# Transformer layer: RWKV and sparse attention mixers, then a mixture-of-experts feed-forward

A Trainium2 kernel in Tile, and a series of changes to it. Each change is traced through the code, then its result is given.

The kernel mixes 512 tokens through RWKV and sparse-attention branches, writes the summed residual into `x1`, normalises it, and routes tokens to 32 experts in 16 pairs with 64 slots per expert. One-hot tiles `G` place tokens into slots; `slot_sums` uses them to find each pair's row indices and weights, `gather_rows` fetches rows from `xn_d`, and `turn` transposes them into `xe`. Each pass of the pair loop runs two matmul halves into `hs`, an activation, a third matmul, and `scatter` calls that add the split result `yh`, `yl` back into `x1`; in every pass but the last, the scatter of the second column half is left to the next pass. `residual(n)` scales one column half of `x1` in place by `ALPHA` and the rows of `gb1` before expert sums reach it, and `overflow` handles experts with more than 64 tokens. Tile derives the semaphores from the tile accesses, and the slots of each tag, such as the three PSUM banks of tag `w` and the single slot of tag `G`, bound what can be in flight.

## The inputs

The reference program's inputs, by name, type and shape:

~~~text
x: float32 [1, 512, 1024]
rel_bias: float32 [32, 8]
w_in: float32 [1, 1024, 5144]
shift_mu: float32 [1, 1792]
rw_w0: float32 [1, 512]
rw_w2: float32 [1, 64, 512]
rw_a0: float32 [1, 512]
rw_a2: float32 [1, 64, 512]
rw_g2: float32 [1, 128, 512]
rw_kk: float32 [1, 512]
rw_ka: float32 [1, 512]
rw_rk: float32 [1, 8, 64]
rw_ln_g: float32 [1, 512]
rw_ln_b: float32 [1, 512]
cmp_pe_k: float32 [1, 32, 64]
cmp_w1_k: float32 [1, 2048, 128]
cmp_w2_k: float32 [1, 128, 64]
cmp_pe_v: float32 [1, 32, 64]
cmp_w1_v: float32 [1, 2048, 128]
cmp_w2_v: float32 [1, 128, 64]
w_up_rwkv: float32 [1, 512, 1024]
w_up_nsa: float32 [1, 512, 1024]
w_out: float32 [1, 1024, 1024]
ln1_g: float32 [1, 1024]
ln1_b: float32 [1, 1024]
router_group_w: float32 [1, 1024, 4]
router_group_b: float32 [1, 4]
router_expert_w: float32 [1, 1024, 32]
router_expert_b: float32 [1, 32]
exp_w1: float32 [1, 32, 1024, 512]
exp_w3: float32 [1, 32, 1024, 512]
exp_w2: float32 [1, 32, 512, 1024]
ln2_g: float32 [1, 1024]
ln2_b: float32 [1, 1024]
~~~

## The kernel

This version passes the check below. Parts that the changes do not touch are left out, as marked.

~~~python
import math
from contextlib import ExitStack, nullcontext
import numpy as np
import concourse.bass as bass
import concourse.tile as tile
from concourse import mybir
from concourse._compat import with_exitstack
F32 = mybir.dt.float32
F32R = mybir.dt.float32r
BF16 = mybir.dt.bfloat16
I32 = mybir.dt.int32
AF = mybir.ActivationFunctionType
ALU = mybir.AluOpType
AX = mybir.AxisListType
PSUM = bass.MemoryType.PSUM
DRAM = bass.MemoryType.DRAM
S = 512
D = 1024
NT = S // 128
KD = D // 128
CH = 64
NCH = S // CH
DECAY_C = math.exp(-0.5)
NEG = -1e30
ALPHA = 2.0 ** 0.25
LN_EPS = 1e-5
GN_EPS = 64e-5
T2, T4, T2N = 9, 7, 7
LAT = 2.5
QLAT = 9.0
HOP = 0.8
NZ = 5
LAG = 1.3
NWARM, EARLY, WOFF, FINE = 2, 7, 2, 9
PAIRS, PQ, LF0, LASTF, SC = 11, 2, 2, 1, 2
LASTC, HALFAT = 256, 6
T5_STARTS = [16, 21, 27, 35, 46, 59, 77, 99, 128, 166, 216, 280, 363, 470, 609]
def _const_layout():
    lay, off = {}, 0
    for n, w in (("ident", 128), ("iota64", 64), ("rev32", 32), ("slot", 4), ("tok", 4), ("ones64", 128), ("ones2", 2), ("ma", 64),
                 ("mr", 64), ("lvl", 2 * 64), ("m16", 64), ("eye16", 256), ("rowm", 4), ("t5", 640), ("tri", 128)):
        lay[n] = (off, w)
        off += w
    return lay, off
CL, CW = _const_layout()
CM, CF = CL["ones64"][0], CL["t5"][0]
def _consts():
    c = np.zeros((128, CW), np.float32)
    def put(n, a):
        o, w = CL[n]
        c[:a.shape[0], o:o + w] = a
# ... lines 52 to 80 left out
    def __init__(self, nc, outs):
        self.nc, self.outs = nc, outs or {}
    def __call__(self, name, dst_fn, src):
        if name in self.outs:
            self.nc.sync.dma_start(dst_fn(self.outs[name]), src)
class PEQueue:
    def __init__(self, nc):
        self.e, self.us = nc.tensor, 0.0
    def matmul(self, out, lhsT, rhs, **kw):
        n = 1
        for s in rhs.shape[1:]:
            n *= s
        self.us += max(n, 256) / 2400 if rhs.dtype == F32R else max(4 * n, 128) / 2400
        return self.e.matmul(out, lhsT, rhs, **kw)
    def transpose(self, out, in_, idn):
        self.us += 0.11
        return self.e.transpose(out, in_, idn)
def run_streams(gens, pe):
    END = object()
# ... lines 100 to 123 left out
def trunk_kernel(ctx, tc, I, cst, out, dbg_outs=None, stop=None):
# ... lines 125 to 129 left out
    constm = ctx.enter_context(tc.tile_pool(name="constm", bufs=1))
    csm = constm.tile([128, CM], F32, name="csm")
    nc.scalar.dma_start(csm[:, 0:128], cst[:, 0:128])
    keep = ctx.enter_context(tc.tile_pool(name="keep", bufs=1))
    frs = ctx.enter_context(ExitStack())
    wp = ctx.enter_context(tc.tile_pool(name="wp", bufs=1))
    ws = wp.tile([128, 4, 1024], F32, name="ws", tag="wu")
    wps = ctx.enter_context(ExitStack())
    wq = wps.enter_context(tc.tile_pool(name="wq", bufs=1))
    mix = ctx.enter_context(ExitStack())
    const = mix.enter_context(tc.tile_pool(name="const", bufs=1))
    csf = const.tile([128, CF - CM], F32, name="csf")
    def C(n):
        o, w = CL[n]
        return csm[:, o:o + w] if o < CM else csf[:, o - CM:o - CM + w]
    ident = C("ident")
    epsln = constm.tile([128, 2], F32, name="epsln")
    nc.gpsimd.memset(epsln[:, 0:1], LN_EPS)
    nc.gpsimd.memset(epsln[:, 1:2], GN_EPS)
    scr = ctx.enter_context(tc.tile_pool(name="dram", bufs=1, space=DRAM))
    yT = keep.tile([128, 2, 4, S], F32, name="yT", tag="k0")
    yrT, ynT = yT[:, 0], yT[:, 1]
    pst = ctx.enter_context(ExitStack())
    ps = pst.enter_context(tc.tile_pool(name="ps", bufs=1, space=PSUM))
    def bank(tag="w"):
        return ps.tile([128, 512], F32, name="ps_" + tag, tag=tag, bufs={"w": 3, "a": 2}.get(tag, 1))
    def bank_a():
        return bank("a")
    rw = mix.enter_context(tc.tile_pool(name="rw", bufs=1))
    nst = ctx.enter_context(ExitStack())
    ns = nst.enter_context(tc.tile_pool(name="ns", bufs=1))
    xh = keep.tile([128, KD, S], F32R, name="xh", tag="k1")
    xl = keep.tile([128, KD, S], F32R, name="xl", tag="k2")
    xin = []
    for t in range(NT):
        xt = rw.tile([128, D], F32, name="xin", tag="t4", bufs=T4)
        nc.sync.dma_start(xt, x2[t * 128:(t + 1) * 128])
        xin.append(xt)
    prow = const.tile([42, 128], F32, name="prow")
    PR = {}
# ... lines 170 to 178 left out
    prm = const.tile([128, 42], F32, name="prm")
    omm = const.tile([128, 14], F32, name="omm")
    def pr(n, j):
        return prm[:, PR[n] + j:PR[n] + j + 1]
    loads = []
    def load_split(pieces, raw3=None, eng=None, hi_eng=nc.scalar.copy):
        raw = wq.tile([128, 1024], F32, name="wraw", tag="wraw", bufs=2)
        loads.append(0)
        n = (len(loads) + WOFF) % 3
        hi, lo = (ws[:, 2 * n + m].bitcast(F32R) if n < 2 else wq.tile([128, 1024], F32R, name="w%d" % m, tag="w%d" % m) for m in range(2))
# ... lines 189 to 194 left out
    def kview(t, w):
        return t[:, :KD * w].rearrange("p (k c) -> p k c", k=KD)
    def zload(c0, w=128, **engs):
        return load_split([(lambda t: kview(t, w), w_in[:, c0:c0 + w].rearrange("(k p) c -> p k c", p=128))], KD * w, **engs)
    warm = rw.tile([128, 1], F32, name="warm")
# ... lines 200 to 213 left out
    lora = const.tile([128, 512], F32, name="lora")
    nc.sync.dma_start(lora[0:64], I["rw_w2"][0])
    nc.sync.dma_start(lora[64:128], I["rw_a2"][0])
    g2 = const.tile([128, 512], F32, name="g2")
    nc.sync.dma_start(g2, I["rw_g2"][0])
    def parameters():
        p = bank()
        pe.transpose(p[:, 0:42], prow, ident[:42, :42])
        nc.scalar.copy(prm, p[:, 0:42])
        nc.gpsimd.tensor_scalar(omm, prm[:, 0:14], -1.0, 1.0, op0=ALU.mult, op1=ALU.add)
# ... lines 224 to 232 left out
    def drain(g):
        for _ in g:
            pass
# ... lines 236 to 249 left out
    def shifted(p, blk, z):
        nc.scalar.activation(z, p, AF.Copy, scale=omm[:, blk:blk + 1])
        nc.vector.scalar_tensor_tensor(z[:, 1:], p[:, :S - 1], prm[:, blk:blk + 1], z[:, 1:],
                                       op0=ALU.mult, op1=ALU.add)
        return z
# ... lines 255 to 267 left out
    def need(*keys):
        while not set(keys) <= done:
            yield None
    def T2t(name):
        return rw.tile([128, S], F32, name=name, tag="t2", bufs=T2)
    def T4t(name, *shape):
        return rw.tile([128] + list(shape), F32, name=name, tag="t4", bufs=T4)
    def c3(t):
        return t.rearrange("p (c t) -> p c t", t=CH)
    def c4(t):
        return t.rearrange("p (m e t) -> p m e t", e=2, t=CH)
    def parts(c):
        b = 64 * (c % 2)
        return slice(b, b + 64), slice(64 - b, 128 - b)
    HS = (slice(0, 64), slice(64, 128))
    zwa = rw.tile([128, S], F32, name="zwa")
    sgl = rw.tile([128, S], F32, name="sgl")
    sts = [rw.tile([128, 128], F32, name="st%d" % i) for i in range(2)]
    for t in sts:
        nc.gpsimd.memset(t, 0.0)
    vpad = rw.tile([128, CH + S], F32, name="vpad")
    nc.gpsimd.memset(vpad[:, 0:CH], 0.0)
    PC = rw.tile([128, 2, NCH], F32, name="PC")
    one = rw.tile([128, CH], F32, name="one")
    nc.gpsimd.memset(one, 1.0)
    def post_wa(p):
        shifted(p, 12, zwa)
        nc.scalar.activation(zwa[0:64], zwa[0:64], AF.Tanh)
    def post_g(p):
        shifted(p, 13, sgl)
        nc.scalar.activation(sgl, sgl, AF.Sigmoid)
    def post_rkv(n, blk):
        def f(p):
            zt[n] = shifted(p, blk, vpad[:, CH:] if n == "v" else rw.tile([128, S], F32, name="z" + n, tag="z" + n, bufs=1))
        return f
# ... lines 303 to 311 left out
    def rwkv_a(j, R):
# ... lines 313 to 329 left out
        P = rw.tile([128, NCH, CH + 1], F32, name="P", tag="P", bufs=1)
# ... lines 331 to 339 left out
        rn = rw.tile([128, 8], F32, name="rn", tag="rn", bufs=1)
# ... lines 341 to 353 left out
        AR = T4t("AR", 4, 4, CH)
# ... lines 355 to 365 left out
        BK = T4t("BK", 4, 4, CH)
# ... lines 367 to 374 left out
        QA = rw.tile([128, 2, NCH, CH], F32, name="QA", tag="QA", bufs=1)
        QR = T4t("QR", 2, NCH, CH)
# ... lines 377 to 392 left out
        d16 = rw.tile([128, 8, 16], F32, name="d16", tag="d16", bufs=1)
        nc.vector.tensor_reduce(d16, dg.rearrange("p q (k c) -> p q c k", c=16), axis=AX.X, op=ALU.add)
        s1 = scr.tile([8, 128, 16], F32, name="s1", tag="s1", bufs=2)
        nc.sync.dma_start(s1.rearrange("q p c -> p q c"), d16)
        Dm = rw.tile([64, 16, 16], F32, name="Dm", tag="d1k", bufs=1)
        nc.sync.dma_start(Dm.rearrange("p r c -> p (r c)"), s1.rearrange("q (a r) c -> (q a) (r c)", r=16))
        X = rw.tile([64, 2, 16, 16], F32, name="X16", tag="X16", bufs=1)
        nc.gpsimd.tensor_copy(X[:, 0], C("eye16")[0:64].rearrange("p (r c) -> p r c", c=16))
        tm = rw.tile([64, 16, 16], F32, name="tm16", tag="tm16", bufs=1)
# ... lines 402 to 411 left out
        BN = BKc
# ... lines 413 to 423 left out
        s2 = scr.tile([2, 64, 256], F32, name="s2", tag="s2", bufs=2)
        nc.sync.dma_start(s2.rearrange("w p x -> p w x"), X.rearrange("p w r c -> p w (r c)"))
        X2c = rw.tile([128, 16, 16], F32, name="x2c", tag="d1k", bufs=1)
        nc.sync.dma_start(X2c, s2.rearrange("w (q a) (r c) -> (a r) (w q) c", a=8, c=16))
        T = T2t("T").rearrange("p (q t) -> p q t", t=CH)
        TT = T2t("TT").rearrange("p (q t) -> p q t", t=CH)
# ... lines 430 to 437 left out
        UV = T4t("UV", NCH, 128)
        LV = T2t("LV").rearrange("p (m h t) -> p m h t", h=2, t=CH)
# ... lines 440 to 461 left out
        def lm(i):
            return C("lvl")[:, None, 64 * i:64 * i + 64].to_broadcast([128, 8, CH])
        def b8(p):
            return p.rearrange("p (q t) -> p q t", t=CH)
        Z = T2t("Z").rearrange("p (q t) -> p q t", t=CH)
# ... lines 467 to 487 left out
    def rwkv_b(j, R):
# ... lines 489 to 492 left out
        for c in range(NCH):
# ... lines 494 to 496 left out
            if c:
                pe.matmul(rp[:, 0:128], ARc[:, c, :], st, start=True, stop=True)
                rh = rw.tile([128, 2, CH], F32, name="rh", tag="rh", bufs=2)
# ... lines 500 to 509 left out
            if c < NCH - 1:
# ... lines 511 to 521 left out
                if c < NCH - 2:
                    sP = rw.tile([128, 128], F32, name="sP", tag="sP", bufs=2)
# ... lines 524 to 530 left out
        mu = rw.tile([128, 8], F32, name="gnm", tag="gnm", bufs=2)
# ... lines 532 to 537 left out
        va = rw.tile([128, 8], F32, name="gnv", tag="gnm", bufs=2)
# ... lines 539 to 558 left out
    rrow_d = scr.tile([8, 640], F32, name="rrow_d")
    rrep_d = [scr.tile([128, 2, 640], F32, name="rrep%d" % j) for j in range(4)]
    def t2n(name, *shape):
        return ns.tile([128] + list(shape), F32, name=name, tag="t2n", bufs=T2N)
    def repeat(j):
        nc.sync.dma_start(rrep_d[j], rrow_d[j::4][None].to_broadcast([128, 2, 640]))
    def strip(j):
        t = ns.tile([128, 2, S], F32, name="strip", tag="strip", bufs=2)
        r = rrep_d[j]
        nc.sync.dma_start(t, bass.AP(tensor=r.tensor, offset=r.offset + 127, ap=[[1279, 128], [640, 2], [1, S]]))
        return t
    def split2(p, name, dup, scale=1.0, W=S):
        lo = ns.tile([128, W], F32R, name=name + "l", tag=name + "l", bufs=1)
        st = [ns.tile([128, W], F32R, name=name + "h%d" % g, tag=name + "h%d" % g, bufs=1) for g in range(2)]
# ... lines 573 to 579 left out
    def post_copy(key, tag, rows, w, func=AF.Copy):
        def f(p):
            zt[key] = ns.tile([128, w], F32, name="zn", tag=tag, bufs=1)
            nc.scalar.activation(zt[key][:rows], p[:rows], func)
        return f
    def post_zc(n, tag):
        def f(p):
            zt["zc" + n] = ns.tile([128, 2, 256], F32, name="zc", tag=tag, bufs=1)
            nc.scalar.copy(zt["zc" + n], p.rearrange("p (i e) -> p e i", e=2))
        return f
    def post_k(n):
        def f(p):
            zt["k%d" % n] = split2(p, "k%d" % n, True)
        return f
    def post_q(p):
        zt["q"] = split2(p, "q", False, scale=0.125)[0]
# ... lines 596 to 599 left out
        def qload(j=j):
            return load_split([(lambda t, g=g: kview(t, 128)[:, :, HS[g]],
                                w_in[:, 1792 + 256 * g + 64 * j:1792 + 256 * g + 64 * j + 64].rearrange("(k p) c -> p k c", p=128))
                               for g in range(2)])
# ... lines 604 to 608 left out
    def nsa():
        t5 = ns.tile([33, 640], F32, name="t5c", tag="strip", bufs=2)
        rb = ns.tile([33, 8], F32, name="rb")
# ... lines 612 to 614 left out
        rrow = ns.tile([8, 640], F32, name="rrow", tag="strip", bufs=2)
# ... lines 616 to 622 left out
        for n in "kv":
# ... lines 624 to 633 left out
            pe0 = ns.tile([16, 128], F32, name="pe0", tag="pe0", bufs=1)
            nc.gpsimd.dma_start(pe0, I["cmp_pe_" + n][0].rearrange("(a e) d -> a (e d)", e=2))
            w2 = ns.tile([128, 64], F32, name="cw2", tag="cw2", bufs=1)
            nc.gpsimd.dma_start(w2, I["cmp_w2_" + n][0])
            w1 = []
            for hf in range(2):
                t = ns.tile([128, KD, 128], F32, name="cw1", tag="strip", bufs=2)
# ... lines 641 to 645 left out
            pe2 = ns.tile([128, 16], F32, name="pe2", tag="pe2", bufs=1)
            nc.vector.tensor_copy(pe2, p[:, 0:16])
            XAs = []
            for hf in range(2):
                XA = t2n("XA", 8, 2, 32)
# ... lines 651 to 664 left out
            hid = ns.tile([128, 2, 32], F32, name="hid", tag="hid", bufs=1)
# ... lines 666 to 668 left out
            if n == "k":
                for g in range(2):
                    pe.matmul(p[HS[g], 0:32], w2, hid[:, g, :], start=True, stop=True)
                kcT = ns.tile([128, 32], F32, name="kcT")
                nc.vector.tensor_copy(kcT, p[:, 0:32])
                kch, kcl = split2(p[:, 0:32], "kc", True, W=32)
            else:
                for g in range(2):
                    pe.matmul(p[32 * g:32 * g + 32, 0:64], hid[:, g, :], w2, start=True, stop=True)
                vc = ns.tile([64, 64], F32, name="vc")
# ... lines 679 to 681 left out
        V = []
# ... lines 683 to 687 left out
        gs = ns.tile([128, 4, 24], F32, name="gs")
        nc.vector.tensor_copy(gs, p[:, 0:96].rearrange("p (i h) -> p i h", i=4))
        done.add("gs")
        def values(n):
# ... lines 692 to 696 left out
            t = ns.tile([128, 4, 128], F32, name="V%d" % n)
# ... lines 698 to 702 left out
        def cmp_scores(j, R):
# ... lines 704 to 719 left out
            m = ns.tile([128, 2, 4], F32, name="cm", tag="cm", bufs=2)
# ... lines 721 to 732 left out
        def cmp_transpose(j, R, Pc):
            p = bank()
            for i in range(4):
                pe.transpose(p[0:64, 128 * i:128 * i + 128], Pc[:, i].rearrange("p g c -> p (g c)"), ident)
            PcT = t2n("PcT", S)
            nc.scalar.copy(PcT[0:64], p[0:64])
            return PcT
        def cmp_pv(j, R, PcT):
            R["o"] = bank("o")
            for g in range(2):
                gp = slice(32 * g, 32 * g + 32)
                pe.matmul(R["o"][HS[g], :], vc[gp, :], PcT[gp, :], start=True, stop=False, tile_position=(32 * g, 64 * g))
        def scores(j, R, br, i):
# ... lines 746 to 757 left out
            for g, p in enumerate(ps2):
                pt = t2n("pt", S)
                sm = ns.tile([128, 2], F32, name="sm", tag="sm", bufs=6)
# ... lines 761 to 787 left out
        def pv(j, R, tps, br, i):
            for kb in range(i + 1):
                for g in range(2):
                    pe.matmul(R["o"][HS[g], 128 * i:128 * i + 128], V[br][:, kb, HS[g]], tps[g][:, kb, :], start=False,
                              stop=br == 1 and i == 3 and kb == 3)
            if (br, i) == (1, 3):
                nc.scalar.copy(ynT[:, j, :], R["o"])
                dbg("y_nsaT", lambda o: o[128 * j:128 * j + 128], ynT[:, j, :])
        units = []
        for j in range(4):
            R = {}
# ... lines 799 to 803 left out
            def score():
                j, R, f, _, _, a = units[s]
                res[s] = yield from f(j, R, *a)
                yield 0.0
# ... lines 808 to 820 left out
        st = yst.enter_context(tc.tile_pool(name="yn", bufs=1))
        zt["ynh"] = st.tile([128, 4, S], F32R, name="ynh")
        zt["ynl"] = st.tile([128, 4, S], F32R, name="ynl")
# ... lines 824 to 827 left out
        zt["keep2"] = ctx.enter_context(tc.tile_pool(name="keep2", bufs=1, side="right"))
        zt["tn"] = zt["keep2"].tile([128, KD, S], F32, name="tn", tag="k3")
        done.add("yn")
    yst = ctx.enter_context(ExitStack())
    zg_d = scr.tile([KD, 128, S], F32, name="zg_d")
    def post_gate_rw(m):
        def f(p):
            t = const.tile([128, S], F32, name="zg", tag="zg", bufs=1)
            nc.scalar.copy(t, p)
            nc.sync.dma_start(zg_d[m], t)
        return f
    def post_gate_n(m):
        def f(p):
            zt["sg"] = zt["st"].tile([128, S], F32, name="sg", tag="sg", bufs=2)
            nc.scalar.activation(zt["sg"], p, AF.Sigmoid)
        return f
    def up_block(m):
        def load():
            return load_split([(lambda t, g=g: t[64 * g:64 * g + 64, 0:512].rearrange("p (k c) -> p k c", k=4),
                                I["w_up_nsa"][0][256 * g:256 * g + 256, 128 * m:128 * m + 128].rearrange("(k p) c -> p k c", p=64))
                               for g in range(2)], 512)
        def run(wt):
            p = bank()
            yield from mm3(p, lambda k: wt[0][:, 128 * k:128 * k + 128], lambda k: wt[1][:, 128 * k:128 * k + 128],
                           lambda k: zt["ynh"][:, k], lambda k: zt["ynl"][:, k], kd=4)
            nc.vector.tensor_mul(zt["tn"][:, m], zt["sg"], p)
        return ("up", m), {"yn"}, load, run
# ... lines 855 to 859 left out
    def pools_up():
        yst.close()
        mix.close()
        mp = zt["mp"] = ctx.enter_context(tc.tile_pool(name="mp", bufs=1, side="right"))
        zt["mh"] = mp.tile([128, KD, S], F32R, name="mh")
        zt["ml"] = mp.tile([128, KD, S], F32R, name="ml")
        m2 = m2st.enter_context(tc.tile_pool(name="m2", bufs=1))
        zt["yrh"] = m2.tile([128, 4, S], F32R, name="yrh")
        zt["yrl"] = m2.tile([128, 4, S], F32R, name="yrl")
# ... lines 869 to 871 left out
        xp = zt["xp"] = ctx.enter_context(tc.tile_pool(name="xp", bufs=1, side="right"))
        zt["x1"] = xp.tile([128, NT, D], F32, name="x1", tag="x1")
        zt["lnst"] = xp.tile([128, NT, 2, 6], F32, name="lnst")
        zt["ring"] = [ctx.enter_context(tc.tile_pool(name="ring" + n, bufs=1, side="right")) for n in "ab"]
        zt["m2"] = m2
    def merge_block(m):
        def load():
            return load_split([(lambda t: t[:, 0:512].rearrange("p (k c) -> p k c", k=4),
                                I["w_up_rwkv"][0][:, 128 * m:128 * m + 128].rearrange("(k p) c -> p k c", p=128))], 512, nc.vector)
# ... lines 881 to 900 left out
    def merged_parts(m):
        nc.scalar.copy(zt["mh"][:, m], zg[m])
        nc.vector.tensor_sub(zt["ml"][:, m], zg[m], zt["mh"][:, m].bitcast(F32))
    def gate(m):
        t = zt["m2"].tile([128, S], F32, name="zg2", tag="zg2", bufs=4)
        nc.sync.dma_start(t, zg_d[m])
        return t
    def wo_src(c, kh):
        return I["w_out"][0][512 * kh:512 * kh + 512, 256 * c:256 * c + 256].rearrange("(k p) c -> p k c", p=128)
    def wo_mm(p, hi, lo, kh, t):
        ts = slice(128 * t, 128 * t + 128)
        for k in range(4):
            n = 0
            for a, b in ((zt["mh"], hi), (zt["mh"], lo), (zt["ml"], hi)):
                pe.matmul(p, a[:, 4 * kh + k, ts], b[:, 256 * k:256 * k + 256], start=kh + k + n == 0,
                          stop=kh == 1 and k == 3 and n == 2)
                n += 1
    def out_block(c, kh):
        def load():
            return load_split([(lambda t: t.rearrange("p (k c) -> p k c", k=4), wo_src(c, kh))], eng=nc.vector)
        def run(wt):
            if (c, kh) == (0, 0):
                merged_parts(7)
                zt["po"] = [bank(t) for t in "aaru"]
                nc.sync.dma_start(zt["x1"], x2.rearrange("(t p) d -> p t d", p=128))
            if (c, kh) == (2, 0):
                zt["po2"] = [bank(t) for t in "wwwo"]
            for t in range(NT):
                wo_mm(zt["po2" if c == 2 else "po"][t][:, 256 * (c % 2):256 * (c % 2) + 256], wt[0], wt[1], kh, t)
            if (c, kh) == (1, 1):
                for t in range(NT):
                    xs = zt["x1"][:, t, 0:512]
                    nc.vector.scalar_tensor_tensor(xs, xs, ALPHA, zt["po"][t], op0=ALU.mult, op1=ALU.add)
                    nc.vector.bn_stats(zt["lnst"][:, t, 0], xs)
# ... lines 935 to 940 left out
    def usrc(n, e):
        return (W1, W3, W2)[n][e].rearrange("(p k) f -> p k f", k=4 if n == 2 else KD)
    def unit(shape, dt=F32):
        pool, tag = slots[0]
        pool = zt.get(pool, pool) if isinstance(pool, str) else pool
        slots.append(slots.pop(0))
        return pool.tile(shape, dt, name="wu", tag=tag)
    def ushape(k):
        return [128, 4, 1024] if k[0] == 2 else [128, KD, 512]
    def prefetch(n):
        for _ in range(n):
            if todo:
                k = todo.pop(0)
                units[k] = unit(ushape(k))
                nc.sync.dma_start(units[k], usrc(*k))
    def quarter(k, q):
        m = ushape(k)[1] // 4
        nc.sync.dma_start(units[k][:, m * q:m * q + m], usrc(*k)[:, m * q:m * q + m])
    def into(t, n=0):
        k = todo.pop(n)
        units[k] = t.rearrange("p k f -> p (k f)").rearrange("p (k f) -> p k f", k=ushape(k)[1])
        return k
    def prefetch_into(ts):
        half = begun[:]
        ks = [begun.pop() if begun else into(t) for t in ts]
        slots.extend(slots[:2])
        del slots[:2]
        for q in range(4):
            for k in ks:
                if k not in half or q < 2:
                    quarter(k, q)
    def prefetch_pair():
        ks = [todo.pop(0), todo.pop(0)]
        m = min(len(todo) // 2, 2)
        if ks[0][0] < 2:
            q = (PQ, PQ, 4)[m]
            pieces = [(k, k + q, 0, 512) for k in range(0, KD, q)]
        else:
            q = [(LF0, 0, 512), (LASTF, 512, 1024 - LASTC), (LASTF, 1024 - LASTC, 1024)] if not m else [(4, 0, 512), (4, 512, 1024)]
            pieces = [(f, f + n, c0, c1) for n, c0, c1 in q for f in range(0, 4, n)]
        for k in ks:
# ... lines 982 to 997 left out
    def first_half():
        half = zt["half"] = hst.enter_context(tc.tile_pool(name="half", bufs=1)).tile([128, 4, 512], F32, name="half")
        nc.sync.dma_start(half, usrc(*order[0])[:, 4:])
        begun.append(into(units[order[0]], todo.index(order[EARLY + 3])))
        for q in (2, 3):
            quarter(begun[0], q)
# ... lines 1004 to 1006 left out
    def early():
        next(el, None)
# ... lines 1009 to 1011 left out
    def chain(f):
        for j in range(4):
            yield from f(j, Rs[j])
# ... lines 1015 to 1019 left out
    m2st.close()
    x1, lnst = zt["x1"], zt["lnst"]
    pers = ctx.enter_context(tc.tile_pool(name="pers", bufs=1, side="right"))
    lnx = frs.enter_context(tc.tile_pool(name="lnx", bufs=1, side="right"))
    def sm(name, *shape, dt=F32):
        return pers.tile([128] + list(shape), dt, name=name, bufs=1)
    V_ = nc.vector
    wr = lnx.tile([128, KD, 36], F32, name="wr")
    nc.sync.dma_start(wr[:, :, 0:4], I["router_group_w"][0].rearrange("(k p) g -> p k g", p=128))
    nc.sync.dma_start(wr[:, :, 4:36], I["router_expert_w"][0].rearrange("(k p) g -> p k g", p=128))
    br = lnx.tile([128, 36], F32, name="br")
# ... lines 1031 to 1040 left out
    zt["ringw"] = ctx.enter_context(tc.tile_pool(name="ringw", bufs=1))
# ... lines 1042 to 1054 left out
    tri = lnx.tile([128, 128], F32, name="tri")
# ... lines 1056 to 1059 left out
    idb = sm("idb", 32, dt=BF16)
    nc.gpsimd.tensor_copy(idb[0:32], ident[0:32, 0:32])
    warm2 = sm("warm2", 1)
    def table(func):
        nc.scalar.activation(warm2, epsln[:, 0:1], func)
    def first_max(oh, vals, m, r, n):
        V_.scalar_tensor_tensor(oh, vals, m, rev[:, 0:n], op0=ALU.is_equal, op1=ALU.mult)
        V_.tensor_reduce(r, oh, axis=AX.X, op=ALU.max)
    def mt(t, i):
        return mx[:, t, i:i + 1]
    for _ in el:
        pass
    p = bank_a()
    pe.transpose(p[:, 0:16], gb1[0:16], ident[:16, :16])
    gbT = lnx.tile([128, 16], F32, name="gbT")
    nc.scalar.copy(gbT, p[:, 0:16])
    wrb = lnx.tile([128, KD, 36], F32, name="wrb")
    ones = lnx.tile([128, 128], F32, name="ones")
    wsum = lnx.tile([128, 72], F32, name="wsum")
# ... lines 1079 to 1083 left out
    wrs, lgb = (lnx.tile([128, 36], F32, name=n) for n in ("wrs", "lgb"))
    lv = lnx.tile([128, NT, 36], F32, name="lv")
    def logit_sums():
        p = bank("u")
        pe.matmul(p[:, 0:72], ones, wsum, start=True, stop=True)
        nc.scalar.copy(wrs, p[:, 0:36])
        V_.tensor_add(lgb, p[:, 36:72], br)
    pl = bank("r")
    def transposes(t, hf):
        xT = lnx.tile([128, 4, 128], F32, name="xT", tag="xT", bufs=2)
        p = bank_a()
        for k in range(4):
            pe.transpose(p[:, 128 * k:128 * k + 128], x1[:, t, 512 * hf + 128 * k:512 * hf + 128 * k + 128], ident)
        nc.scalar.copy(xT, p.rearrange("p (k t) -> p k t", k=4))
        return xT
    def logits(t, hf, xT):
        for k in range(4):
            mm = pe.matmul(pl[:, 36 * t:36 * t + 36], xT[:, k], wr[:, 4 * hf + k], start=t + hf + k == 0,
                           stop=t == NT - 1 and hf == 1 and k == 3, skip_group_check=True)
        return mm
    def router(t):
# ... lines 1105 to 1118 left out
    def place(t):
        p = bank("u")
        for q in range(t + 1):
            pe.matmul(p[:, 0:32], trib if q == t else oneb, selb[:, q], start=q == 0, stop=q == t)
        last = V_.scalar_tensor_tensor(posm[:, t], p[:, 0:32], 1.0, selb[:, t], op0=ALU.add, op1=ALU.mult)
        nc.scalar.copy(pos[:, t], p[:, 0:32])
        return last
    def weights(t):
        V_.tensor_scalar(mt(t, 1), mt(t, 0), -1.0, None, op0=ALU.mult)
# ... lines 1128 to 1139 left out
    def stats(t, p):
        xs = x1[:, t, 512:]
        V_.scalar_tensor_tensor(xs, xs, ALPHA, p, op0=ALU.mult, op1=ALU.add)
        V_.bn_stats(lnst[:, t, 1], xs)
# ... lines 1144 to 1148 left out
    def normed(t):
        nc.scalar.activation(x1[:, t], x1[:, t], AF.Identity, scale=lsd[:, t], bias=nmu[:, t])
        nc.scalar.dma_start(xn_d[128 * t:128 * t + 128], x1[:, t])
    xn_d = scr.tile([S, D], F32, name="xn_d")
    table(AF.Sqrt)
    for t in range(NT):
# ... lines 1155 to 1160 left out
        logits(t, 0, xa)
        if not t:
            logit_sums()
        wo_mm(p[:, 256:], *wo2[1], 1, t)
# ... lines 1165 to 1181 left out
    G_ = {}
    def places(e0, ts):
        if e0 not in G_:
            G_[e0] = pers.tile([128, NT, 4, 64], F32R, name="G", tag="G")
        for t in ts:
            V_.tensor_tensor(G_[e0][:, t], posm[:, t, e0:e0 + 4, None].to_broadcast([128, 4, 64]),
                             C("iota64")[:, None, :].to_broadcast([128, 4, 64]), op=ALU.is_equal)
    me = ctx.enter_context(tc.tile_pool(name="me", bufs=1, side="right"))
    places(0, range(NT - 1))
    pk = [bank(b) for b in "wo"]
    pk = [pk[k // 4][:, 128 * (k % 4):128 * (k % 4) + 128] for k in range(KD)]
    def gather_first(t):
        for k in range(KD):
            pe.matmul(pk[k], x1[:, t, k::KD], G_[0][:, t, 0:2].rearrange("p e s -> p (e s)").bitcast(F32),
                      start=k % 4 == 0 and t == 0, stop=k % 4 == 3 and t == NT - 1, skip_group_check=True)
    iv = place(NT - 1)
    with tc.issue_after(mm.ins):
        for t in range(NT - 1):
            gather_first(t)
        p = bank("a")
        for _ in range(NWARM):
            mm = pe.matmul(p[:, 0:256], x1[:, 0, 0:128], x1[:, 0, 0:256], start=True, stop=True)
    places(0, [NT - 1])
    with tc.issue_after(mm.ins):
        gather_first(NT - 1)
    def evacuate(xe, k, p):
        if k % 2:
            return V_.tensor_scalar(xe[:, k], p, gq[:, 0, k:k + 1], gq[:, 1, k:k + 1], op0=ALU.mult, op1=ALU.add)
        else:
            return nc.scalar.activation(xe[:, k], p, AF.Identity, scale=gq[:, 0, k:k + 1], bias=gq[:, 1, k:k + 1])
    def xtile():
        return me.tile([128, KD, 128], F32, name="xe", tag="xe", bufs=3)
    def row_indices(v, n):
        f, idx = (me.tile([128, 1], d, name="ix%d" % j, tag="ix%d" % j, bufs=2) for j, d in enumerate((F32, I32)))
        V_.tensor_scalar(f[0:n], v, 0.0, 4096.0, op0=ALU.is_equal, op1=ALU.mult)
        V_.scalar_tensor_tensor(idx[0:n], v, -1.0, f[0:n], op0=ALU.add, op1=ALU.add)
        return idx
    def gather_rows(v, n):
        idx = row_indices(v, n)
        xg = me.tile([128, D], F32, name="xg", tag="xg", bufs=2)
        nc.gpsimd.memset(xg[0:n], 0.0)
        nc.gpsimd.indirect_dma_start(out=xg[0:n], out_offset=None, in_=xn_d,
                                     in_offset=bass.IndirectOffsetOnAxis(ap=idx[0:n, 0:1], axis=0),
                                     bounds_check=S - 1, oob_is_err=False)
        return xg
    def slot_sums(i, c0, c1):
        G, o = G_[4 * (i // 2)], 2 * (i % 2)
        p = bank()[:, 0:c1 - c0]
        for t in range(NT):
            pe.matmul(p, G[:, t, o:o + 2, :].rearrange("p e s -> p (e s)"), wsp[:, t, i, c0:c1], start=t == 0,
                      stop=t == NT - 1)
        return p
    def pair(i):
        p = slot_sums(i, 0, 6)
        wv = me.tile([128, 2], F32, name="wv", tag="wv", bufs=5)
        for a in range(2):
            hp = slice(64 * a, 64 * a + 64)
            V_.tensor_copy(wv[hp, 1:2], p[hp, 2 * a + 1:2 * a + 2])
            V_.tensor_add(wv[hp, 0:1], p[hp, 2 * a:2 * a + 1], wv[hp, 1:2])
        wvs[i] = wv[:, 0:1]
        if i > 1:
            xgs[i] = gather_rows(p[:, 4:5], 128)
    xes = {0: xtile()}
    ia = [evacuate(xes[0], k, pk[k]) for k in range(KD)][-2]
    wvs, xgs = {}, {}
    xgs[1] = gather_rows(slot_sums(1, 4, 6)[:, 0:1], 128)
    with tc.issue_after(ia.ins), tc.issue_after(iv.ins):
        for t in range(NT):
            weights(t)
    cnt = sm("cnt", 32)
    def lists():
        p = bk("w")
        for t in range(NT):
            pe.transpose(p[0:32, 128 * t:128 * t + 128], posm[:, t], ident)
        nc.scalar.copy(posT[0:32], p[0:32])
        p = bk("w")
        for q in range(NT):
            pe.matmul(p[:, 0:32], oneb, selb[:, q], start=q == 0, stop=q == NT - 1)
        V_.tensor_copy(cnt, p[:, 0:32])
    def overflow_lists():
        ext, one32, ends, off = (sm(n, 32) for n in ("ext", "one32", "ends", "off"))
        V_.tensor_scalar(ext, cnt, 64.0, None, op0=ALU.is_gt)
        for b in range(2, 8):
            V_.scalar_tensor_tensor(ext, cnt, 64.0 * b, ext, op0=ALU.is_gt, op1=ALU.add)
        V_.memset(one32, 1.0)
        V_.tensor_tensor_scan(ends, one32, ext, 0.0, op0=ALU.mult, op1=ALU.add)
        toti = sm("toti", 1, dt=I32)
        V_.tensor_copy(toti, ends[:, 31:32])
        V_.tensor_sub(off, ends, ext)
        V_.tensor_scalar(off, off, -1.0, 64.0, op0=ALU.add, op1=ALU.mult)
        qo = mle
        V_.tensor_add(qo, pos, off[:, None, :].to_broadcast([128, NT, 32]))
        V_.tensor_scalar(qo, qo, 1.0, None, op0=ALU.add)
        V_.scalar_tensor_tensor(qo, pos, 64.0, qo, op0=ALU.is_ge, op1=ALU.mult)
        qp = sm("qp", 2, NT)
        for n, o in ((0, o1), (1, o2)):
            V_.tensor_mul(wse, qo, o)
            V_.tensor_reduce(qp[:, n], wse, axis=AX.X, op=ALU.add)
        return ends, toti, qp
    banks = {"w": ["w"], "h": ["a", "a", "o"], "y": ["r", "u"]}
    def bk(tag):
        t = banks[tag].pop(0)
        banks[tag].append(t)
        return bank(t)
    def turn(xg, xe, n=128):
        for h in range(2):
            p = bk("w")
            for k in range(4):
                pe.transpose(p[:, 128 * k:128 * k + n], xg[0:n, 4 * h + k::KD], ident[:n, :n])
            for k in range(4):
                evacuate(xe, 4 * h + k, p[:, 128 * k:128 * k + n])
    HALVES = [slice(0, 512), slice(512, 1024)]
    PARTS = [slice(0, 512), slice(512, 1024 - LASTC), slice(1024 - LASTC, 1024)]
    def add_sum(t, n, p):
        xs = x1[:, t, PARTS[n]]
        return V_.scalar_tensor_tensor(xs, xs, 1.0, p, op0=ALU.mult, op1=ALU.add, accum_out=xsum[:, t, n:n + 1])
    def scatter(n, add=None, ts=range(NT), cols=HALVES):
        w = cols[n].stop - cols[n].start
        for t in ts:
            p = bk("w")[:, 0:w]
            pe.matmul(p, ST[:, 128 * t:128 * t + 128], yh[:, 0:w], start=True, stop=False)
            pe.matmul(p, ST[:, 128 * t:128 * t + 128], yl[:, 0:w], start=False, stop=True)
            if add is None:
                V_.tensor_add(x1[:, t, cols[n]], x1[:, t, cols[n]], p)
            else:
                add(t, n, p)
    def row(m, n):
        p = bk("w")
        for k in range(4):
            r = 8 * m + 4 * n + k
            pe.matmul(p[:, 128 * k:128 * k + 128], ident[0:16, r:r + 1].to_broadcast([16, 128]), gb1[0:16], start=True, stop=True)
        return p
    def residual(n):
        g, b = row(0, n), row(1, n)
        for t in range(NT):
            xs = x1[:, t, 512 * n:512 * n + 512]
            V_.scalar_tensor_tensor(xs, xs, ALPHA, g, op0=ALU.mult, op1=ALU.mult)
            V_.scalar_tensor_tensor(xs, b, ALPHA, xs, op0=ALU.mult, op1=ALU.add)
    def fmajor(p):
        return p.rearrange("p (q f) -> p f q", f=4)
    def overflow(ends, toti, qp):
# ... lines 1323 to 1326 left out
        with tc.For_i(0, tot, 1):
# ... lines 1328 to 1340 left out
            Gw = pers.tile([128, NT, 64], F32, name="Gw", tag="G")
            V_.tensor_add(Gw, Gs[:, 0], Gs[:, 1])
            p = bk("w")
            for t in range(NT):
                pe.matmul(p[0:64, 0:1], Gw[:, t], C("tok")[:, t:t + 1], start=t == 0, stop=t == NT - 1)
            xe = sl[:, 0:512].rearrange("p (k s) -> p k s", k=KD)
            turn(gather_rows(p[0:64, 0:1], 64), xe, 64)
            hs = []
            for W in (W1, W3):
                w = wu.rearrange("p (k f) -> p k f", k=KD)
                nc.sync.dma_start(w, W[bass.ds(er, 1)].rearrange("e (p k) f -> p (e k) f", k=KD))
                p = bk("h")
                for k in range(KD):
                    pe.matmul(p[0:64], xe[:, k], w[:, k], start=k == 0, stop=k == KD - 1)
                hs.append(p)
            h = sl[0:64, 512:1024].rearrange("p (f q) -> p f q", f=4)
            nc.scalar.activation(h, fmajor(hs[0][0:64]), AF.Silu)
            V_.tensor_mul(h, h, fmajor(hs[1][0:64]))
            p = bk("w")
            for f in range(4):
                pe.transpose(p[:, 64 * f:64 * f + 64], h[:, f], ident[:64, :64])
            hT = sl[:, 1024:1280].rearrange("p (f s) -> p f s", f=4)
            nc.scalar.copy(hT, p[:, 0:256].rearrange("p (f s) -> p f s", f=4))
            p = bk("w")
            for n in range(2):
                for t in range(NT):
                    pe.matmul(p[0:64, 0:1], Gs[:, n, t], wt[:, n, t], start=n + t == 0, stop=n + t == NT)
            wv = sm("wvs", 1)
            V_.tensor_copy(wv[0:64], p[0:64, 0:1])
            p = bk("w")
            for t in range(NT):
                pe.transpose(p[0:64, 128 * t:128 * t + 128], Gw[:, t], ident)
            ST = mh.tile([64, S], F32, name="STs", tag="h")
            V_.tensor_copy(ST, p[0:64])
            w = wu.rearrange("p (k f) -> p k f", k=4)
            nc.sync.dma_start(w, W2[bass.ds(er, 1)].rearrange("e (p k) f -> p (e k) f", k=4))
            ysl = sl[0:64, 0:1024]
            for n in range(2):
                cs = slice(512 * n, 512 * n + 512)
                p = bk("h")
                for f in range(4):
                    pe.matmul(p[0:64], hT[:, f], w[:, f, cs], start=f == 0, stop=f == 3)
                nc.scalar.activation(ysl[:, cs], p[0:64], AF.Copy, scale=wv[0:64])
            for t in range(NT):
                for n, cs in enumerate(PARTS):
                    p = bk("w")[:, 0:cs.stop - cs.start]
                    pe.matmul(p, ST[:, 128 * t:128 * t + 128], ysl[:, cs], start=True, stop=True)
                    add_sum(t, n, p)
            V_.tensor_scalar(cur, cur, 64.0, None, op0=ALU.add)
    def slot_places(es):
        p = bk("w")
        for a in range(2):
            pe.matmul(p[64 * a:64 * a + 64], idb[0:32, es[a]:es[a] + 1].to_broadcast([32, 64]), posT[0:32], start=True, stop=True)
        ST = mh.tile([128, S], F32R, name="ST", tag="ST")
        V_.tensor_scalar(ST, p, C("slot")[:, 0:1], None, op0=ALU.is_equal)
        return ST
    def after(ins):
        return tc.issue_after(ins.ins) if ins else nullcontext()
    for i in range(16):
        es = (2 * i, 2 * i + 1)
        xe = xes.pop(i)
        end = i == 15
        hs = []
        for n in range(2):
            w = [units.pop((n, e)) for e in es]
            p = bk("h")
            for k in range(KD):
                for a in range(2):
                    wk = zt["half"][:, k - 4] if i + n + a == 0 and k > 3 else w[a][:, k]
                    m3 = pe.matmul(p[64 * a:64 * a + 64], xe[:, k, 64 * a:64 * a + 64], wk, start=k == 0, stop=k == KD - 1)
            hs.append(p)
            if end and not n:
                scatter(1)
                wv, ST = wvs.pop(i), slot_places(es)
            if i > PAIRS:
                prefetch_pair() if todo else None
            elif i > FINE:
                prefetch(2)
            else:
                prefetch_into(w)
        if not i:
            hst.close()
            mh = ctx.enter_context(tc.tile_pool(name="mh", bufs=1))
        h = mh.tile([128, 4, 128], F32, name="h", tag="h")
        nc.scalar.activation(h, fmajor(hs[0]), AF.Silu)
        V_.tensor_mul(h, h, fmajor(hs[1]))
        if i and not end:
            with tc.issue_after(m3.ins):
                scatter(1, None, range(SC))
        elif not i:
            residual(0)
            lists()
            pair(0)
            pair(1)
            wv, ST = wvs.pop(i), slot_places(es)
        p = bk("w")
        for f in range(4):
            pe.transpose(p[:, 128 * f:128 * f + 128], h[:, f], ident)
        hT = mh.tile([128, 4, 128], F32, name="hT", tag="h")
        nc.scalar.copy(hT, p.rearrange("p (f s) -> p f s", f=4))
        if i and not end:
            scatter(1, None, range(SC, NT))
            wv, ST = wvs.pop(i), slot_places(es)
        if not i:
            over = overflow_lists()
            residual(1)
        if i < 15:
            xes[i + 1] = xtile()
            turn(xgs.pop(i + 1), xes[i + 1])
        if i % 2 == 0 and i < 14:
            places(2 * i + 4, range(NT))
            pair(i + 2)
            pair(i + 3)
        w = [units.pop((2, e)) for e in es]
        cols = PARTS if end else HALVES
        for n, cs in enumerate(cols):
            last = n == len(cols) - 1
            m = cs.stop - cs.start
            p = bk("y")[:, 0:m]
            with after(mm if n else None):
                for f in range(4):
                    for a in range(2):
                        mm = pe.matmul(p[64 * a:64 * a + 64], hT[:, f, 64 * a:64 * a + 64], w[a][:, f, cs], start=f == 0, stop=f == 3)
            if last and end:
                overflow(*over)
            elif n and not end:
                scatter(0)
            yh = mh.tile([128, 512], F32R, name="yh", tag="yh")
            yl = mh.tile([128, 512], F32R, name="yl", tag="yl")
            nc.scalar.activation(yh[:, 0:m], p, AF.Identity, scale=wv)
            if last and end:
                nc.scalar.activation(warm2, yh[:, 0:1].bitcast(F32), AF.Sqrt, scale=0.0, bias=epsln[:, 0:1])
            V_.scalar_tensor_tensor(yl[:, 0:m], p, wv, yh[:, 0:m].bitcast(F32), op0=ALU.mult, op1=ALU.subtract)
            if end and not last:
                scatter(n, add_sum, cols=PARTS)
        if i > PAIRS:
# ... lines 1477 to 1484 left out
    pieces = [HALVES, [slice(0, D)], [slice(0, D)], HALVES]
    last = {}
    def order(eng, fn, *a, **k):
        if eng in last:
            with tc.issue_after(last[eng].ins):
                last[eng] = fn(*a, **k)
        else:
            last[eng] = fn(*a, **k)
    def mean(t, n, p):
        order("v", add_sum, t, n, p)
# ... lines 1495 to 1499 left out
        if t == 2:
            order("a", nc.scalar.activation, y, x1[:, 0], AF.Identity, scale=lsd[:, 0], bias=nmr)
            for cs in pieces[0]:
                order("p", nc.gpsimd.tensor_mul, y[:, cs], y[:, cs], lnq[:, 0, cs])
                order("p", nc.gpsimd.tensor_add, y[:, cs], y[:, cs], lnq[:, 1, cs])
        sq = me.tile([128, D], F32, name="sq", tag="xe", bufs=3)
        order("a", nc.scalar.activation, sq, x1[:, t], AF.Square, bias=nmu[:, t], accum_out=lsd[:, t])
        order("a", nc.scalar.activation, lsd[:, t], lsd[:, t], AF.Sqrt, scale=1.0 / D, bias=epsln[:, 0:1])
    V_.tensor_add(xsum[:, :, 0], xsum[:, :, 0], xsum[:, :, 1])
    scatter(2, mean, cols=PARTS)
    for t in range(1, NT):
        y = yo[:, t]
        order("v", V_.scalar_tensor_tensor, y, x1[:, t], nmu[:, t], lnq[:, 0], op0=ALU.add, op1=ALU.mult)
        order("v", V_.reciprocal, lsd[:, t], lsd[:, t])
        for cs in pieces[t]:
# ... lines 1515 to 1517 left out
_INS = ['x', 'rel_bias', 'w_in', 'shift_mu', 'rw_w0', 'rw_w2', 'rw_a0', 'rw_a2', 'rw_g2', 'rw_kk', 'rw_ka', 'rw_rk',
# ... lines 1519 to 1521 left out
def kernel(**inputs):
# ... lines 1523 to 1527 left out
    aps = {k: nc.dram_tensor(k, a.shape, mybir.dt.from_np(a.dtype), kind="ExternalInput").ap()
           for k, a in arrays.items()}
    out = nc.dram_tensor("out_0_dram", (1, S, D), F32, kind="ExternalOutput").ap()
# ... lines 1531 to 1536 left out
~~~

## The check

Each version is built for the chip and then run in the instruction-level simulator with its race detector on. The run must end, and the outputs must be finite and agree with the reference within bounds. A version can fail by a data race (a PSUM bank conflict among them), a semaphore race, a deadlock, NaN or inf, wrong values, a read of memory that it has not written, or a refusal by the build. The simulator fills memory that was never written with NaN and refuses most reads of bytes that still belong to an earlier tile. Tile gives a tile its slot at its first write; tiles of one tag take their slots in the order in which the code first writes them, while other ready work may be reordered; a deadlock over slots is found when the kernel is built.

## Change 1, to the kernel above

~~~diff
--- before.py
+++ after.py
@@ -1189,11 +1189,10 @@
     me = ctx.enter_context(tc.tile_pool(name="me", bufs=1, side="right"))
     places(0, range(NT - 1))
     pk = [bank(b) for b in "wo"]
-    pk = [pk[k // 4][:, 128 * (k % 4):128 * (k % 4) + 128] for k in range(KD)]
     def gather_first(t):
-        for k in range(KD):
-            pe.matmul(pk[k], x1[:, t, k::KD], G_[0][:, t, 0:2].rearrange("p e s -> p (e s)").bitcast(F32),
-                      start=k % 4 == 0 and t == 0, stop=k % 4 == 3 and t == NT - 1, skip_group_check=True)
+        for n in range(2):
+            pe.matmul(pk[n], G_[0][:, t, 0:2].rearrange("p e s -> p (e s)").bitcast(F32), x1[:, t, 512 * n:512 * n + 512],
+                      start=t == 0, stop=t == NT - 1)
     iv = place(NT - 1)
     with tc.issue_after(mm.ins):
         for t in range(NT - 1):
@@ -1241,8 +1240,21 @@
         wvs[i] = wv[:, 0:1]
         if i > 1:
             xgs[i] = gather_rows(p[:, 4:5], 128)
+    def turn(xg, xe, n=128):
+        last = None
+        for h in range(2):
+            p = bank()
+            for k in range(4):
+                pe.transpose(p[:, 128 * k:128 * k + n], xg[0:n, 4 * h + k::KD], ident[:n, :n])
+            for k in range(4):
+                e = evacuate(xe, 4 * h + k, p[:, 128 * k:128 * k + n])
+                last = last if k % 2 else e
+        return last
     xes = {0: xtile()}
-    ia = [evacuate(xes[0], k, pk[k]) for k in range(KD)][-2]
+    xg = me.tile([128, D], F32, name="xg", tag="xg", bufs=2)
+    nc.scalar.copy(xg[:, 0:512], pk[0])
+    V_.tensor_copy(xg[:, 512:1024], pk[1])
+    ia = turn(xg, xes[0])
     wvs, xgs = {}, {}
     xgs[1] = gather_rows(slot_sums(1, 4, 6)[:, 0:1], 128)
     with tc.issue_after(ia.ins), tc.issue_after(iv.ins):
@@ -1254,11 +1266,11 @@
         for t in range(NT):
             pe.transpose(p[0:32, 128 * t:128 * t + 128], posm[:, t], ident)
         nc.scalar.copy(posT[0:32], p[0:32])
+    def overflow_lists():
         p = bk("w")
         for q in range(NT):
             pe.matmul(p[:, 0:32], oneb, selb[:, q], start=q == 0, stop=q == NT - 1)
         V_.tensor_copy(cnt, p[:, 0:32])
-    def overflow_lists():
         ext, one32, ends, off = (sm(n, 32) for n in ("ext", "one32", "ends", "off"))
         V_.tensor_scalar(ext, cnt, 64.0, None, op0=ALU.is_gt)
         for b in range(2, 8):
@@ -1283,13 +1295,6 @@
         t = banks[tag].pop(0)
         banks[tag].append(t)
         return bank(t)
-    def turn(xg, xe, n=128):
-        for h in range(2):
-            p = bk("w")
-            for k in range(4):
-                pe.transpose(p[:, 128 * k:128 * k + n], xg[0:n, 4 * h + k::KD], ident[:n, :n])
-            for k in range(4):
-                evacuate(xe, 4 * h + k, p[:, 128 * k:128 * k + n])
     HALVES = [slice(0, 512), slice(512, 1024)]
     PARTS = [slice(0, 512), slice(512, 1024 - LASTC), slice(1024 - LASTC, 1024)]
     def add_sum(t, n, p):
@@ -1409,6 +1414,10 @@
                     wk = zt["half"][:, k - 4] if i + n + a == 0 and k > 3 else w[a][:, k]
                     m3 = pe.matmul(p[64 * a:64 * a + 64], xe[:, k, 64 * a:64 * a + 64], wk, start=k == 0, stop=k == KD - 1)
             hs.append(p)
+            if i < 2 and not n:
+                residual(i)
+                if i:
+                    pair(1)
             if end and not n:
                 scatter(1)
                 wv, ST = wvs.pop(i), slot_places(es)
@@ -1428,11 +1437,8 @@
             with tc.issue_after(m3.ins):
                 scatter(1, None, range(SC))
         elif not i:
-            residual(0)
             lists()
             pair(0)
-            pair(1)
-            wv, ST = wvs.pop(i), slot_places(es)
         p = bk("w")
         for f in range(4):
             pe.transpose(p[:, 128 * f:128 * f + 128], h[:, f], ident)
@@ -1442,8 +1448,7 @@
             scatter(1, None, range(SC, NT))
             wv, ST = wvs.pop(i), slot_places(es)
         if not i:
-            over = overflow_lists()
-            residual(1)
+            wv, ST = wvs.pop(i), slot_places(es)
         if i < 15:
             xes[i + 1] = xtile()
             turn(xgs.pop(i + 1), xes[i + 1])
@@ -1451,6 +1456,8 @@
             places(2 * i + 4, range(NT))
             pair(i + 2)
             pair(i + 3)
+        if i == 1:
+            over = overflow_lists()
         w = [units.pop((2, e)) for e in es]
         cols = PARTS if end else HALVES
         for n, cs in enumerate(cols):
~~~

The change gathers the first pair's rows slot-major into `xg` and turns them with an earlier-defined `turn`, moves `residual(1)` and `pair(1)` into iteration 1's first matmul half, and defers `overflow_lists()`, now computing `cnt`, to iteration 1. Two things are to be checked: whether `residual(1)` precedes every `scatter(1)` into `x1`, and whether `G_[0]` still owns the slot of tag `G` when `pair(1)` reads it.

`residual(i)` stands after `hs.append(p)` for `i < 2 and not n`, so `residual(1)` updates columns 512 to 1023 of `x1` between the two matmul halves of iteration 1. Iteration 0 calls only `scatter(0)`, and the first `scatter(1, None, range(SC))` comes after both halves of iteration 1. The rescaling precedes every add.

Pool `pers` has `bufs=1`, so tag `G` has one slot, held by `G_[0]`. In iteration 0 `places(4, range(NT))` makes `G_[4]`, whose first write waits until every reader of `G_[0]` is done. `pair(1)`, now in iteration 1, calls `slot_sums(1, 0, 6)`, which reads `G_[4 * (1 // 2)]`, that is `G_[0]`.

The bank of that call has tag `w`. `pair(2)` in iteration 0 takes an earlier tile of tag `w`, first written by a matmul that reads `G_[4]`. First writes within a tag keep code order, so `pair(1)` waits for `pair(2)`, `pair(2)` for `G_[4]`, `G_[4]` for the slot of `G_[0]`, and that slot for `pair(1)`. The circle is closed.

Verdict: it deadlocks.

Result: the version deadlocked.

~~~text
DeadlockException: Deadlock detected!
Tile wu_6741 (needed by I-6742, InstDMACopy from kernel.py::955) is waiting for a slot of tag 'wu' (without tag= or offset=, a tile's tag is its name) of pool 'ringa' (bufs=1); all of that tag's slots are held by wu_5409.
Tile wu_6743 (needed by I-6744, InstDMACopy from kernel.py::955) is waiting for a slot of tag 'k0' of pool 'keep' (bufs=1); all of that tag's slots are held by wu_5532.
Tile wu_6406 (needed by I-6407, InstDMACopy from kernel.py::955) is waiting for a slot of tag 'k1' of pool 'keep' (bufs=1); all of that tag's slots are held by wu_5179.
Tile wu_6408 (needed by I-6409, InstDMACopy from kernel.py::955) is waiting for a slot of tag 'k2' of pool 'keep' (bufs=1); all of that tag's slots are held by wu_5288.
[cut]
~~~

## Change 2, to the kernel above

~~~diff
--- before.py
+++ after.py
@@ -1189,11 +1189,10 @@
     me = ctx.enter_context(tc.tile_pool(name="me", bufs=1, side="right"))
     places(0, range(NT - 1))
     pk = [bank(b) for b in "wo"]
-    pk = [pk[k // 4][:, 128 * (k % 4):128 * (k % 4) + 128] for k in range(KD)]
     def gather_first(t):
-        for k in range(KD):
-            pe.matmul(pk[k], x1[:, t, k::KD], G_[0][:, t, 0:2].rearrange("p e s -> p (e s)").bitcast(F32),
-                      start=k % 4 == 0 and t == 0, stop=k % 4 == 3 and t == NT - 1, skip_group_check=True)
+        for n in range(2):
+            pe.matmul(pk[n], G_[0][:, t, 0:2].rearrange("p e s -> p (e s)").bitcast(F32), x1[:, t, 512 * n:512 * n + 512],
+                      start=t == 0, stop=t == NT - 1)
     iv = place(NT - 1)
     with tc.issue_after(mm.ins):
         for t in range(NT - 1):
@@ -1241,8 +1240,21 @@
         wvs[i] = wv[:, 0:1]
         if i > 1:
             xgs[i] = gather_rows(p[:, 4:5], 128)
+    def turn(xg, xe, n=128):
+        last = None
+        for h in range(2):
+            p = bank()
+            for k in range(4):
+                pe.transpose(p[:, 128 * k:128 * k + n], xg[0:n, 4 * h + k::KD], ident[:n, :n])
+            for k in range(4):
+                e = evacuate(xe, 4 * h + k, p[:, 128 * k:128 * k + n])
+                last = last if k % 2 else e
+        return last
     xes = {0: xtile()}
-    ia = [evacuate(xes[0], k, pk[k]) for k in range(KD)][-2]
+    xg = me.tile([128, D], F32, name="xg", tag="xg", bufs=2)
+    nc.scalar.copy(xg[:, 0:512], pk[0])
+    V_.tensor_copy(xg[:, 512:1024], pk[1])
+    ia = turn(xg, xes[0])
     wvs, xgs = {}, {}
     xgs[1] = gather_rows(slot_sums(1, 4, 6)[:, 0:1], 128)
     with tc.issue_after(ia.ins), tc.issue_after(iv.ins):
@@ -1283,13 +1295,6 @@
         t = banks[tag].pop(0)
         banks[tag].append(t)
         return bank(t)
-    def turn(xg, xe, n=128):
-        for h in range(2):
-            p = bk("w")
-            for k in range(4):
-                pe.transpose(p[:, 128 * k:128 * k + n], xg[0:n, 4 * h + k::KD], ident[:n, :n])
-            for k in range(4):
-                evacuate(xe, 4 * h + k, p[:, 128 * k:128 * k + n])
     HALVES = [slice(0, 512), slice(512, 1024)]
     PARTS = [slice(0, 512), slice(512, 1024 - LASTC), slice(1024 - LASTC, 1024)]
     def add_sum(t, n, p):
@@ -1409,6 +1414,8 @@
                     wk = zt["half"][:, k - 4] if i + n + a == 0 and k > 3 else w[a][:, k]
                     m3 = pe.matmul(p[64 * a:64 * a + 64], xe[:, k, 64 * a:64 * a + 64], wk, start=k == 0, stop=k == KD - 1)
             hs.append(p)
+            if not i and not n:
+                residual(0)
             if end and not n:
                 scatter(1)
                 wv, ST = wvs.pop(i), slot_places(es)
@@ -1428,11 +1435,9 @@
             with tc.issue_after(m3.ins):
                 scatter(1, None, range(SC))
         elif not i:
-            residual(0)
             lists()
             pair(0)
             pair(1)
-            wv, ST = wvs.pop(i), slot_places(es)
         p = bk("w")
         for f in range(4):
             pe.transpose(p[:, 128 * f:128 * f + 128], h[:, f], ident)
@@ -1442,7 +1447,7 @@
             scatter(1, None, range(SC, NT))
             wv, ST = wvs.pop(i), slot_places(es)
         if not i:
-            over = overflow_lists()
+            wv, ST = wvs.pop(i), slot_places(es)
             residual(1)
         if i < 15:
             xes[i + 1] = xtile()
@@ -1451,6 +1456,8 @@
             places(2 * i + 4, range(NT))
             pair(i + 2)
             pair(i + 3)
+        if i == 1:
+            over = overflow_lists()
         w = [units.pop((2, e)) for e in es]
         cols = PARTS if end else HALVES
         for n, cs in enumerate(cols):
~~~

The change gathers the first pair's rows slot-major into `xg` and turns them with an earlier-defined `turn`, runs `residual(0)` between iteration 0's two matmul halves, and defers `slot_places` and `overflow_lists()`. Two things are to be checked: whether `xes[0]` receives the same columns in the same layout as before, and whether `mle`, `pos` and `cnt` hold what `overflow_lists()` needs in iteration 1.

`gather_first` now has `G_[0]` as the stationary operand and 512 columns of `x1` as the moving one, so `pk[n]` holds 128 slots by 512 columns, one full bank, summed over `t` from 0 to 3. Two copies fill `xg[:, 0:512]` and `xg[:, 512:1024]`. `turn` transposes `xg[0:n, 4 * h + k::KD]` and evacuates it with index `4 * h + k`. Column 8q + k of slot s lands in partition q of `xe[:, k]` at position s, exactly where the stationary `x1[:, t, k::KD]` put it, with the same `gq` scale and bias.

`lists()` still writes `cnt` in iteration 0, and `sm` gives `cnt` its own tag. `place(t)` writes `pos[:, t]`, and `iv = place(NT - 1)` stands before the loop. `mle` is scratch: `V_.tensor_add(qo, pos, ...)` fills it before `qo` is read. `over` is set in iteration 1 and used in iteration 15.

`residual(0)` still precedes `scatter(0)`, and `slot_places(es)` follows `lists()` and `pair(0)`, which supply `posT` and `wvs[0]`. Tag `xg` has two slots: the new `xg` and `xgs[1]` take them, and both are turned before `pair(2)` and `pair(3)` need them.

Verdict: it passes the check.

Result: the version passed the check.

## Change 3, on top of change 2

~~~diff
--- before.py
+++ after.py
@@ -1266,11 +1266,11 @@
         for t in range(NT):
             pe.transpose(p[0:32, 128 * t:128 * t + 128], posm[:, t], ident)
         nc.scalar.copy(posT[0:32], p[0:32])
+    def overflow_lists():
         p = bk("w")
         for q in range(NT):
             pe.matmul(p[:, 0:32], oneb, selb[:, q], start=q == 0, stop=q == NT - 1)
         V_.tensor_copy(cnt, p[:, 0:32])
-    def overflow_lists():
         ext, one32, ends, off = (sm(n, 32) for n in ("ext", "one32", "ends", "off"))
         V_.tensor_scalar(ext, cnt, 64.0, None, op0=ALU.is_gt)
         for b in range(2, 8):
@@ -1414,8 +1414,8 @@
                     wk = zt["half"][:, k - 4] if i + n + a == 0 and k > 3 else w[a][:, k]
                     m3 = pe.matmul(p[64 * a:64 * a + 64], xe[:, k, 64 * a:64 * a + 64], wk, start=k == 0, stop=k == KD - 1)
             hs.append(p)
-            if not i and not n:
-                residual(0)
+            if i < 2 and not n:
+                residual(i)
             if end and not n:
                 scatter(1)
                 wv, ST = wvs.pop(i), slot_places(es)
@@ -1437,7 +1437,6 @@
         elif not i:
             lists()
             pair(0)
-            pair(1)
         p = bk("w")
         for f in range(4):
             pe.transpose(p[:, 128 * f:128 * f + 128], h[:, f], ident)
@@ -1448,11 +1447,12 @@
             wv, ST = wvs.pop(i), slot_places(es)
         if not i:
             wv, ST = wvs.pop(i), slot_places(es)
-            residual(1)
         if i < 15:
             xes[i + 1] = xtile()
             turn(xgs.pop(i + 1), xes[i + 1])
         if i % 2 == 0 and i < 14:
+            if not i:
+                pair(1)
             places(2 * i + 4, range(NT))
             pair(i + 2)
             pair(i + 3)
~~~

The change computes `cnt` inside `overflow_lists()`, moves `residual(1)` into iteration 1 after its first matmul half, and runs `pair(1)` after iteration 0's `turn`. Two things are to be checked: whether `pair(1)` reads `G_[0]` before `places(4, ...)` takes the slot of tag `G`, and whether `residual(1)` rescales the second half of `x1` before any `scatter(1)` adds to it.

`pair(1)` stands in iteration 0 directly before `places(2 * i + 4, range(NT))`. Its `slot_sums(1, 0, 6)` reads `G_[0]`, and its bank of tag `w` comes before those of `pair(2)` and `pair(3)`. The single slot of tag `G` therefore passes to `G_[4]` once matmuls that need nothing of `G_[4]` are done. The preceding `turn(xgs.pop(i + 1), xes[i + 1])` needs `xgs[1]`, which the line before the `weights` loop fills; `pair(1)` skips `gather_rows` because of `if i > 1`. `wvs[1]` is popped only in iteration 1.

`residual(1)` now runs in iteration 1 after the first matmul half. Iteration 0 calls only `scatter(0)`, which touches columns 0 to 511, and the first `scatter(1, None, range(SC))` follows both halves of iteration 1. Both update `x1` in place on VectorE, and Tile keeps overlapping accesses in code order, so columns 512 to 1023 are scaled once before any add. Later gathers read `xn_d`, which the scaling leaves alone.

`overflow_lists()` writes `cnt` before its first `is_gt` reads it.

Verdict: it passes the check.

Result: the version passed the check.

## Change 4, on top of change 3

~~~diff
--- before.py
+++ after.py
@@ -1416,6 +1416,8 @@
             hs.append(p)
             if i < 2 and not n:
                 residual(i)
+                if i:
+                    pair(1)
             if end and not n:
                 scatter(1)
                 wv, ST = wvs.pop(i), slot_places(es)
~~~

The change adds a call of `pair(1)` after `residual(1)` in iteration 1, in addition to the call in iteration 0. Two things are to be checked: whether `wvs[1]` holds the weights of pair 1 when iteration 1 pops it, and whether the `G_[0]` that `slot_sums` reads in iteration 1 still owns the slot of tag `G` after `places(4, ...)`.

`wvs[i] = wv[:, 0:1]` is an assignment under the key 1 in both calls, and `wvs.pop(i)` in iteration 1 stands after the second one, so it takes the tile of the added call. That tile is computed from `G_[0]` and `wsp[:, t, 1, 0:6]`, the operands of the first call. Tag `wv` has five slots for the five tiles of pairs 0, 1, 2, 3 and the repeat. The key names the right pair.

The added call reads `G_[0]` again in `slot_sums(1, 0, 6)`, after `residual(1)`. Tag `G` in `pers` has one slot, and `places(4, range(NT))` of iteration 0 needs it for `G_[4]`. A slot is released only after all accessors of its tile, so `G_[4]` waits for the added call.

That call's bank has tag `w`, and `pair(2)` takes an earlier tile of the tag, first written by a matmul on `G_[4]`. First writes within a tag follow code order: the added call waits for `pair(2)`, `pair(2)` for `G_[4]`, and `G_[4]` for the added call. The build finds this circle.

Verdict: it deadlocks.

Result: the version deadlocked.

~~~text
DeadlockException: Deadlock detected!
Tile wu_6751 (needed by I-6752, InstDMACopy from kernel.py::955) is waiting for a slot of tag 'wu' (without tag= or offset=, a tile's tag is its name) of pool 'ringa' (bufs=1); all of that tag's slots are held by wu_5409.
Tile wu_6753 (needed by I-6754, InstDMACopy from kernel.py::955) is waiting for a slot of tag 'k0' of pool 'keep' (bufs=1); all of that tag's slots are held by wu_5532.
Tile wu_6416 (needed by I-6417, InstDMACopy from kernel.py::955) is waiting for a slot of tag 'k1' of pool 'keep' (bufs=1); all of that tag's slots are held by wu_5179.
Tile wu_6418 (needed by I-6419, InstDMACopy from kernel.py::955) is waiting for a slot of tag 'k2' of pool 'keep' (bufs=1); all of that tag's slots are held by wu_5288.
[cut]
~~~

## Change 5, on top of change 2

~~~diff
--- before.py
+++ after.py
@@ -1414,8 +1414,6 @@
                     wk = zt["half"][:, k - 4] if i + n + a == 0 and k > 3 else w[a][:, k]
                     m3 = pe.matmul(p[64 * a:64 * a + 64], xe[:, k, 64 * a:64 * a + 64], wk, start=k == 0, stop=k == KD - 1)
             hs.append(p)
-            if not i and not n:
-                residual(0)
             if end and not n:
                 scatter(1)
                 wv, ST = wvs.pop(i), slot_places(es)
~~~

The change removes the call of `residual(0)` that stood after iteration 0's first matmul half. Two things are to be checked: whether the first half of `x1` is scaled by `ALPHA` and the `gb1` rows before `scatter(0)` adds to it, and whether the banks of tag `w` still rotate without a wait that cannot be met.

`normed(t)` leaves `x1[:, t]` scaled by `lsd[:, t]` and shifted by `nmu[:, t]`. After that, `ALPHA` and the rows of `gb1` reach `x1` only in `residual(n)`, through `row(0, n)` and `row(1, n)`, for columns 512·n to 512·n + 511. The two removed lines held the call with n = 0; `residual(1)` under `if not i:` stays.

When `scatter(0)` of iteration 0 adds the first expert sums, columns 0 to 511 therefore still hold x, while columns 512 to 1023 hold ALPHA·(g·x + b), with ALPHA = 2^0.25 = 1.19. All later `scatter(0)` adds go onto the unscaled half. The last normalisation takes one `lsd[:, t]` over 1024 columns, so the missing factor and bias on half of them do not cancel, and the expert sums weigh too much there.

Tag `w` has three banks. The removal takes the two `row` tiles of that call out of the sequence, and the tiles left keep their order and readers, so no wait is added. Every access is ordered; the values in `x1` are wrong.

Verdict: it gives wrong values.

Result: the version gave wrong values.

~~~text
output 0 (1, 512, 1024): relative error 8.771e-02 (under 2e-2 is asked for); farthest at (0, 115, 234): -86.05001831054688 for -98.17247772216797
~~~
